# Stick-breaking attention plus gated convolution, output projection, residual and RMS normalisation

A Trainium2 kernel in Tile, and a series of changes to it. Each change is traced through the code, then its result is given.

The kernel walks one list, `pieces`: each weight piece is loaded into a `raw` tile, split into a high and a low F32R part, and used by TensorE in three matmuls per product, with seven-product block sums for the pairs in `sevens(g)`. Attention, convolution, norm and mixing of group g run as `tasks` while group g+1's weights stream: `later` gives a task a position, `run_tasks(i)` picks the smallest position not above i, and a generator's yield gives the position at which it resumes. In groups 1 to 7 a slot is the run A, B, T, U, p, q that `slot` indexes; slots 10 and 13 (`BARE`) have no p and q. ScalarE does activations and most copies, VectorE and GpSimd most of the arithmetic. Most working tiles share tags of pool `wk`, which has `bufs=1`, so the code's order of last use and next first write decides whether a slot comes free; Tile adds the waits.

## The inputs

The reference program's inputs, by name, type and shape:

~~~text
x: float32 [1, 256, 4096]
meta_tokens: float32 [16, 4096]
norm_g: float32 [1, 4096]
w_in: float32 [1, 4096, 16384]
conv_w: float32 [1, 3, 2048]
attn_norm_g: float32 [1, 2048]
conv_norm_g: float32 [1, 2048]
w_out: float32 [1, 4096, 4096]
final_norm_g: float32 [4096]
~~~

## The kernel

This version passes the check below. Parts that the changes do not touch are left out, as marked.

~~~python
import math
from contextlib import ExitStack
import concourse.bass as bass
import concourse.tile as tile
from concourse import mybir
from concourse._compat import with_exitstack
F32 = mybir.dt.float32
F32R = mybir.dt.float32r
I32 = mybir.dt.int32
AF = mybir.ActivationFunctionType
ALU = mybir.AluOpType
AX = mybir.AxisListType
P = 128
D = 4096
KC = D // P
SEQ = 256
META = 16
L = SEQ + META
XROW = 320
HEADS = 16
UNITS = 32
UNITS_PER = 16
GROUPS = 8
EPS = 1e-6
ZW = 416
NEG = -1.0e30
SEED = float(0x5F1FFFF9)
NA = 2.38924456
NB = 0.703952253
RS = -0.375 * NB
WARM = 10
LOADS, SPLITS, RING = 7, 4, 6
HELD = (1, 4, 7, 10, 13)
LENT = (2, 0, 5, 3, 8, 6, 11, 9, 14, 12, 15)
SJ = (2, 0, 1, 5, 3, 4, 8, 6, 7, 11, 9, 10, 14, 12, 13, 15)
BARE = (10, 13)
OUT_ORDERS = (
    (0, 1, 2, 3, 4, 5, 6, 7, 8, 12, 9, 14, 10, 15, 11, 13),
    (0, 1, 2, 3, 8, 4, 9, 5, 10, 6, 11, 7, 12, 14, 13, 15),
    (0, 1, 2, 8, 3, 9, 4, 10, 5, 11, 6, 12, 7, 13, 14, 15),
    (0, 1, 8, 2, 9, 3, 10, 4, 11, 5, 12, 6, 13, 7, 14, 15),
)
OUT_SJ = (8, 9, 10, 11, 12, 13)
MIXED = {(0, "A"): 1, (1, "B"): 2, (3, "A"): 3, (6, "B"): 4, (7, "B"): 6, (10, "A"): 5}
def hwid(g):
    return 384 if g == GROUPS + 3 else 512
def sevens(g):
    return OUT_SJ[1:3] if g == GROUPS else OUT_SJ if g > GROUPS else SJ if g else ()
def seven(g, j):
    return j in sevens(g)
def in_pieces():
    out, zone = [], []
    def pair(g, j):
        for q in "ABTU" if seven(g, j) else "AB":
            out.append((q, g, j))
    def block(u, b, kcs):
        for kc in kcs:
            out.append(("p", (u, b), kc))
    def blocks_of(g, pairs):
        return [(2 * g + u, b, kcs) for u, b in pairs for kcs in ((0, 1), (2, 3))]
    first = ((0, 0), (0, 1), (0, 2), (0, 3), (1, 0), (1, 1), (1, 2))
    last = ((1, 3),)
    for g in range(GROUPS):
        if g:
            for t in blocks_of(g - 1, last):
                block(*t)
        else:
            for j in range(KC // 2):
                pair(g, j)
                if 4 <= j < 13:
                    out.append(("x", j - 4))
        zone += [("R", g)] * (len(out) - len(zone))
        todo = blocks_of(g, first)
        for c, j in enumerate(sevens(g)):
            pair(g, j)
            if c not in BARE:
# ... lines 77 to 79 left out
        zone += [("S", g)] * (len(out) - len(zone))
    for i, t in enumerate(blocks_of(GROUPS - 1, last)):
        block(*t)
        if i:
            out.append(("m", 0))
    zone += [("Z", GROUPS - 1)] * (len(out) - len(zone))
    return out, zone
G0, CW0, AG0, CG0, NPAR = 0, 32, 80, 96, 112
@with_exitstack
def kernel_body(ctx, tc, xt, xin, xm, par, fg, w1, w2, out):
    nc = tc.nc
    const = ctx.enter_context(tc.tile_pool(name="const", bufs=1))
    wk = ctx.enter_context(tc.tile_pool(name="wk", bufs=1))
    wp = ctx.enter_context(tc.tile_pool(name="wp", bufs=4))
    wp.tile([P, 56], F32, name="pad_w", bufs=1)
    wk.tile([P, 46], F32, name="pad_wk")
    pp = ctx.enter_context(tc.tile_pool(name="pp", bufs=1, space=bass.MemoryType.PSUM))
    dp = ctx.enter_context(tc.tile_pool(name="dp", bufs=1, space=bass.MemoryType.DRAM))
# ... lines 98 to 100 left out
    def bank(nm, i=None):
        if i is None:
            i = free[0][turn[0] % len(free[0])]
            turn[0] += 1
        return pp.tile([P, 512], F32, tag=f"b{i}", name=nm)
    ones = wk.tile([P, P], F32, tag="zl0", name="ones")
# ... lines 107 to 110 left out
    pt = const.tile([P, NPAR], F32, name="pt")
    nc.sync.dma_start(out=pt, in_=par)
    pieces, zone = in_pieces()
    ends, fin, top = {}, {}, {}
    for i, p in enumerate(pieces):
        if p[0] == "p":
            ends[p[1]] = i
        elif p[0] in "ABTU":
            top[p[1]] = i
        if p[0] == "p" and zone[i][0] == "S":
            fin[p[1][0] // 2] = i
    n1 = len(pieces)
    for g in range(GROUPS, GROUPS + 4):
        for at_, j in enumerate(OUT_ORDERS[g - GROUPS]):
            for q in "ABTU" if seven(g, j) else "AB":
                pieces.append((q, g, j))
                if g == GROUPS and (at_, q) in MIXED:
                    pieces.append(("m", MIXED[at_, q]))
                if g == GROUPS + 1 and (at_, q) == (4, "A"):
                    pieces.append(("k", 6))
        fin[g] = len(pieces) - 1
    for kc in range(8):
        pieces.append(("o", 8, kc))
    n = len(pieces)
    real = [i for i, p in enumerate(pieces) if p[0] in "ABTUpo"]
    nth = {i: sum(k < i for k in real) for i in range(n)}
    where, c1, c2 = {}, 0, 0
    for i, p in enumerate(pieces):
        if p[0] in "pAB" and i < n1:
            where[i] = w1[c1]
            c1 += 1
# ... lines 142 to 144 left out
    sumd = {j: dp.tile([P, 2, 4, P], F32, name=f"sumd{j}") for j in LENT}
    mixd = [dp.tile([P, 4, SEQ], F32, name=f"mixd{g}") for g in range(GROUPS - 1)]
    ident = const.tile([P, P], F32, name="ident")
# ... lines 148 to 150 left out
    eight = const.tile([P, META], F32, name="eight")
# ... lines 152 to 156 left out
    at = const.tile([P, 4 * P], F32, name="at")
    nc.vector.memset(at[:, :P], 0.0)
    a3 = const.tile([META, P], F32, name="a3")
    nc.vector.memset(a3, 0.0)
    zmask = const.tile([P, L], F32, name="zmask")
# ... lines 162 to 164 left out
    half = const.tile([P, 1], F32, name="half")
    nc.vector.memset(half, 0.5)
    rstd = const.tile([P, L], F32, name="rstd")
    rstd2 = const.tile([P, SEQ + 2], F32, name="rstd2")
    rt = const.tile([P, 2], F32, name="rt")
    rq = const.tile([P, 2], F32, name="rq")
    rt2 = const.tile([P, 2], F32, name="rt2")
    fac = const.tile([P, 8], F32, name="fac")
    sq9 = const.tile([P, 9], F32, name="sq9")
# ... lines 174 to 186 left out
    def small(nm):
        return [wk.tile([P, 8], F32, tag=f"sm{i}", name=f"{nm}{i}") for i in range(3)]
    xctx = ExitStack()
    xp = xctx.enter_context(tc.tile_pool(name="xp", bufs=1, side="right"))
    xs = [xp.tile([P, 4, 2, XROW], F32R, name=f"xs{j}") for j in range(8)]
    xp.tile([P, 40], F32, name="pad_x")
    sctx = ExitStack()
    sp = sctx.enter_context(tc.tile_pool(name="sp", bufs=1))
    S = {j: sp.tile([P, 2, 4, P], F32R, name=f"sum{j}") for j in HELD}
    xr = {}
    def load_x(j, parts=1):
        t = wk.tile([P, 2, L], F32, tag="cb0" if j % 2 else "cq", name=f"xr{j}")
        for i in range(parts):
            c = slice(2 * i // parts, 2 * (i + 1) // parts)
            nc.sync.dma_start(out=t[:, c, :], in_=xt[:, 2 * j + c.start:2 * j + c.stop, :])
        xr[j] = t
# ... lines 203 to 219 left out
    def lent(j):
        return sp.tile([P, 2, 4, P], F32R, tag="lent", name=f"lent{j}", bufs=2)
    def late_sums(j):
        x = xs[j // 2][:, 2 * (j % 2):2 * (j % 2) + 2, :, META:L].bitcast(F32)
        t = wk.tile([P, 2, SEQ], F32, tag="cb1", name=f"xt{j}")
        nc.vector.tensor_tensor(out=t, in0=x[:, :, 0], in1=x[:, :, 1], op=ALU.add)
        d = lent(j)
        f = raw_sums(t, j)
        yield 3
        nc.scalar.copy(out=d[:, 0], in_=f)
        yield 1
        nc.vector.tensor_tensor(out=d[:, 1], in0=f, in1=d[:, 0].bitcast(F32), op=ALU.subtract)
        yield 1
        nc.sync.dma_start(out=sumd[j], in_=d.bitcast(F32))
    def kept_sums(d, t, j):
        f = raw_sums(t, f"o{j}", V)
        yield 1
        nc.scalar.copy(out=d[:, 0], in_=f)
        yield 1
        nc.vector.tensor_tensor(out=d[:, 1], in0=f, in1=d[:, 0].bitcast(F32), op=ALU.subtract)
    def raw_sums(t, j, v=nc.gpsimd):
        a11, a21 = t[:, 0, :P], t[:, 0, P:]
        a12, a22 = t[:, 1, :P], t[:, 1, P:]
        f = wk.tile([P, 4, P], F32, tag="u2", name=f"sf{j}", bufs=2)
        v.tensor_tensor(out=f[:, 0, :], in0=a21, in1=a22, op=ALU.subtract)
        v.tensor_tensor(out=f[:, 2, :], in0=a11, in1=a21, op=ALU.subtract)
        v.tensor_tensor(out=f[:, 1, :], in0=f[:, 0, :], in1=a11, op=ALU.subtract)
        v.tensor_tensor(out=f[:, 3, :], in0=a12, in1=f[:, 1, :], op=ALU.add)
        return f
    def token_sums(dst, t, j):
        f = raw_sums(t, j)
        nc.scalar.copy(out=dst[:, 0], in_=f)
        nc.vector.tensor_tensor(out=dst[:, 1], in0=f, in1=dst[:, 0].bitcast(F32), op=ALU.subtract)
    mixh, mixl = [], []
    def open_mix(g0):
        if g0 == 0:
            sctx.close()
        mixp = ctx.enter_context(tc.tile_pool(name=f"mixp{g0}", bufs=1))
        mixh.extend(mixp.tile([P, 4, SEQ], F32R, name=f"mixh{g}") for g in range(g0, g0 + 4))
        mixl.extend(mixp.tile([P, 4, SEQ], F32R, name=f"mixl{g}") for g in range(g0, g0 + 4))
    raws, splits, S2 = {}, {}, {}
    def load(i):
# ... lines 262 to 269 left out
        t = wp.tile([P, 1024], F32, tag="raw", name=f"raw{i}", bufs=5)
# ... lines 271 to 288 left out
    def split(i):
# ... lines 290 to 298 left out
        if p[0] in "mk":
            t = raws.pop(i).rearrange("p (a b) -> p a b", a=4)
            if p[0] == "k":
                for q in range(2):
                    S2[12 + q] = wk.tile([P, 2, 4, P], F32R, tag="cb0" if q else "cq", name=f"osum{12 + q}")
# ... lines 304 to 307 left out
            for q in range(2):
                j = 2 * p[1] + q
                if j in OUT_SJ and j < 12:
                    S2[j] = fgs["pool"].tile([P, 2, 4, P], F32R, tag=f"keep{j - 8}", name=f"osum{j}")
# ... lines 312 to 317 left out
        if n - 8 <= i < n - RING:
            h, lo = (fgs["pool"].tile([P, 1024], F32R, tag=f"keep{2 * (i - n + 8) + q}", name=f"keep{i}_{q}")
                     for q in range(2))
        else:
            h = wp.tile([P, 1024], F32R, tag="wh", name=f"wh{i}", bufs=RING)
            lo = wp.tile([P, 1024], F32R, tag="wl", name=f"wl{i}", bufs=RING)
        splits[i] = (h, lo)
        def low(c):
            nc.vector.tensor_tensor(out=lo[:, c], in0=t[:, c], in1=h[:, c].bitcast(F32), op=ALU.subtract)
# ... lines 327 to 331 left out
        if parts == 2:
            return
        if two and p[0] == "A":
            sums[p] = t
        elif two:
            s = wp.tile([P, 1024], F32, tag="tt", name=f"t{i}", bufs=1)
            sums[("T",) + p[1:]], sums[("U",) + p[1:]] = s, t
        def rest():
            if not two or p[0] == "A":
                low(slice(0, w))
                return
            a = sums.pop(("A",) + p[1:])
            c1, c2 = slice(0, hw), slice(hw, 2 * hw)
            nc.vector.tensor_tensor(out=s[:, :2 * hw].rearrange("p (a b) -> p a b", a=2),
                                    in0=a[:, :2 * hw].rearrange("p (a b) -> p a b", a=2),
                                    in1=t[:, c2].unsqueeze(1).broadcast_to([P, 2, hw]), op=ALU.add)
            nc.vector.tensor_tensor(out=t[:, c2], in0=a[:, c2], in1=s[:, c1], op=ALU.add)
            low(c1)
            nc.vector.tensor_tensor(out=t[:, c1], in0=t[:, c1], in1=t[:, c2], op=ALU.add)
        return rest
    psum = {}
    def mm_k(ps, b, k, h, lo):
        x = xs[k // 4][:, k % 4, :, :L]
        s = 0 if b < 2 else META - 2
        o = ps[:, s:L]
        nc.tensor.matmul(out=o, lhsT=h, rhs=x[:, 0, s:], start=k == 0, stop=False)
        nc.tensor.matmul(out=o, lhsT=h, rhs=x[:, 1, s:], start=False, stop=False)
        nc.tensor.matmul(out=o, lhsT=lo, rhs=x[:, 0, s:], start=False, stop=k == KC - 1)
    def mm_p(key, j, a, h, lo):
        o = psum[key][:, :hwid(key[0])]
        last = left[key] == 1
        nc.tensor.matmul(out=o, lhsT=a[1], rhs=h, start=key not in begun, stop=False)
        begun.add(key)
        nc.tensor.matmul(out=o, lhsT=a[0], rhs=h, start=False, stop=False)
        nc.tensor.matmul(out=o, lhsT=a[0], rhs=lo, start=False, stop=last)
        left[key] -= 1
    begun, left = set(), {}
    D11, D12, D21, D22, P1, P5, P7, P6 = range(8)
    USES = {"A": (P1, D12), "B": (D11,), "T": (P5, P7), "U": (D21, P6)}
    def works(i):
        _, g, j = pieces[i]
        lo_, hi_ = slice(0, hwid(g)), slice(hwid(g), 2 * hwid(g))
        def a(t, kk):
            k = 2 * j + kk
            if g >= GROUPS:
                return [m[k // 4][:, k % 4, t * P:(t + 1) * P] for m in (mixh, mixl)]
            return [xs[k // 4][:, k % 4, q, META + t * P:META + (t + 1) * P] for q in range(2)]
        if not seven(g, j):
            return {"A": ((D11, a(0, 0), lo_), (D21, a(1, 0), lo_), (D12, a(0, 1), hi_), (D22, a(1, 1), hi_)),
                    "B": ((D11, a(0, 1), lo_), (D21, a(1, 1), lo_), (D12, a(0, 0), hi_), (D22, a(1, 0), hi_))}
        def s(q):
            t = (S2 if g >= GROUPS else S)[j]
            return [t[:, 0, q - 1], t[:, 1, q - 1]]
        return {"A": ((D12, s(4), hi_), (P1, a(0, 0), lo_)), "B": ((D11, a(0, 1), lo_),),
                "T": ((P5, s(1), lo_), (P7, s(3), hi_)), "U": ((D21, a(1, 1), lo_), (P6, s(2), hi_))}
    for q, g, j in (p for p in pieces if p[0] in "ABTU"):
        for o in USES[q] if seven(g, j) else (D11, D21, D12, D22):
            left[g, o] = left.get((g, o), 0) + 1
    def mm_in(i):
        p = pieces[i]
        if p[0] in "xmk":
            return
# ... lines 394 to 407 left out
    def block_bank(i):
        kind, g = zone[i]
        (u, b), d = pieces[i][1], 4 * (g % 2)
        if kind == "R":
            return d + 2
        if kind == "Z":
            return d
        return d + D22 if g else (4, 5, 6, 0, 1, 2, 4)[4 * u + b]
    def spare(i):
        kind, g = zone[i] if i < n1 else ("Z", GROUPS - 1)
        d = 4 * (g % 2)
        if kind == "R":
            return [d + 3, 7 - d] if g else [7]
        if kind == "Z":
            return [d + 3, d + 1, d + 2]
        return [d + D22] if g else [7]
    tasks, now = [], [0]
    def later(at, fn, *args):
        tasks.append((at, fn, args))
    def run_tasks(i):
        while True:
            ready = [t for t in tasks if t[0] <= i]
            if not ready:
                return
            t = min(ready, key=lambda t: t[0])
            tasks.remove(t)
            g = t[2] if t[1] is None else t[1](*t[2])
            if g is not None:
                k = next(g, None)
                if k is not None:
                    tasks.append((after(i, k) if k else i, None, g))
    V, A, G, T = nc.vector, nc.scalar, nc.gpsimd, nc.tensor
    def finish_stats():
        sst = wk.tile([P, 8], F32, tag="sm3", name="sst")
        V.tensor_reduce(out=sst[:, 0:1], in_=sq9[:, 0:4], axis=AX.X, op=ALU.add)
        V.tensor_reduce(out=sst[:, 1:2], in_=sq9[:, 4:8], axis=AX.X, op=ALU.add)
        V.tensor_copy(out=sst[:, 2:3], in_=sq9[:, 8:9])
        rep = wk.tile([P, 3, P], F32, tag="u2", name="rep", bufs=2)
        for i in range(3):
            V.tensor_scalar(out=rep[:, i, :], in0=ones, scalar1=sst[:, i:i + 1], scalar2=None, op0=ALU.mult)
        ss = bank("ss_x")
        T.matmul(out=ss[:, :META], lhsT=rep[:, 2, :], rhs=eight, start=True, stop=True)
        T.matmul(out=ss[:, META:META + P], lhsT=rep[:, 0, :], rhs=ident, start=True, stop=True)
        T.matmul(out=ss[:, META + P:L], lhsT=rep[:, 1, :], rhs=ident, start=True, stop=True)
        x, y, t = (wk.tile([P, L], F32, tag=q, name=f"st{q}", bufs=2 if q == "u2" else 1) for q in ("u2", "zl0", "kT1"))
        u = rsqrt_raw(ss[:, :L], 32, EPS, x, y, t)
        V.tensor_scalar(out=rstd, in0=u, scalar1=RS, scalar2=None, op0=ALU.mult)
        V.tensor_tensor(out=rstd2, in0=rstd[:, META - 2:], in1=rstd[:, META - 2:], op=ALU.mult)
        u = rsqrt_raw(sst[:, :2], D, EPS, *(q[:, :2] for q in small("rt")))
        V.tensor_scalar(out=rt, in0=u, scalar1=RS, scalar2=None, op0=ALU.mult)
        V.tensor_scalar(out=rq, in0=rt, scalar1=1.0 / math.sqrt(P), scalar2=None, op0=ALU.mult)
        V.tensor_tensor(out=rt2, in0=rt, in1=rt, op=ALU.mult)
        for q in range(4):
            V.tensor_scalar(out=fac[:, 2 * q:2 * q + 2], in0=rt if q < 2 else rt2, scalar1=RS, scalar2=None,
                            op0=ALU.mult)
    def blocks(dst, src, n, i, engines):
        d = dst.rearrange("p (c x) -> p c x", c=n)
        s = src.rearrange("p (c x) -> p c x", c=n)
        for j in range(4):
            e = engines[(i + j) % len(engines)]
            e(out=d[32 * j:32 * j + 32, :, 32 * i:32 * i + 32], in_=s[32 * i:32 * i + 32, :, 32 * j:32 * j + 32])
    cy = {}
    def k_block(u, src):
        kt = wk.tile([P, L], F32, tag=f"kT{u % 2}", name=f"kT{u}")
        V.tensor_tensor(out=kt, in0=src, in1=rstd, op=ALU.mult)
        hd[u, "k"] = kt
    def v_block(u, src, at_, at2):
        vt = wk.tile([P, 448], F32, tag="zm", name=f"vt{u}")
        G.memset(vt[:, L:L + META], 0.0)
        V.tensor_tensor(out=vt[:, :L], in0=src, in1=rstd, op=ALU.mult)
        def vtrans():
            y = wk.tile([P, 416], F32, tag="zs", name=f"yv{u}")
            V.transpose(out=y[:, :L + META], in_=vt[:, :L + META])
            later(at2, vcopies, y)
        def vcopies(y):
            vv = wk.tile([P, 2 * P], F32, tag=f"vv{u % 2}", name=f"vv{u}")
            for i, k in enumerate((0, 1, 1, 1) if u < 2 else (0, 0, "p", 1) if u % 2 else (0, 0, "p", "p")):
                if k:
                    yield k
                blocks(vv, y[:, :2 * P], 2, i, (A.copy,))
            yield 1 if u < 2 else 0 if u % 2 else "p"
            v3 = wk.tile([META, P], F32, tag=f"v3{u % 2}", name=f"v3{u}")
            for i in range(4):
                A.copy(out=v3[:, 32 * i:32 * i + 32], in_=y[32 * i:32 * i + META, 2 * P:2 * P + 32])
            hd[u, "v"] = (vv, v3)
        later(at_, vtrans)
    def c_block(u, src):
        c = wk.tile([P, SEQ + 2], F32, tag="cc", name=f"cc{u}")
        V.tensor_tensor(out=c, in0=src, in1=rstd2, op=ALU.mult)
        hd[u, "c"] = c
    def h_block(u, src, at_):
        c = hd.pop((u, "c"))
        V.tensor_tensor(out=c, in0=src, in1=c, op=ALU.mult)
        def conv():
            y = wk.tile([P, SEQ], F32, tag=f"cy{u % 2}", name=f"cy{u}")
            w = [pt[:, CW0 + 3 * u + i:CW0 + 3 * u + i + 1] for i in range(3)]
            A.mul(out=y, in_=c[:, 0:SEQ], mul=w[0])
            yield "p"
            V.scalar_tensor_tensor(out=y, in0=c[:, 1:SEQ + 1], scalar=w[1], in1=y, op0=ALU.mult, op1=ALU.add)
            V.scalar_tensor_tensor(out=y, in0=c[:, 2:SEQ + 2], scalar=w[2], in1=y, op0=ALU.mult, op1=ALU.add)
            cy[u] = y
        later(at_, conv)
    def plain_block(u, b, e):
        ps = psum.pop((u, b, "p"))
        if b == 0:
            k_block(u, ps[:, :L])
        elif b == 1:
            g = u // 2
            v_block(u, ps[:, :L], *((after(e, 1), after(e, 2)) if not g else
                                    ((slot(g, 14, "p"), slot(g + 1, 1, "U")) if u < 15 else (slot(g, 13, "U"), slot(g, 14, "U"))) if u % 2 else
                                    (slot(g, 8, "p"), slot(g, 9, "U"))))
        elif b == 2:
            c_block(u, ps[:, META - 2:L])
        else:
            h_block(u, ps[:, META - 2:L], slot(u // 2 + 1, 0, "p") if u % 2 and u < 15 else
                    slot(u // 2, 11, "U") if u % 2 == 0 and u else after(e, 1 if u else 8))
    gr = {}
    def evict(g):
        s = gr[g] = {}
        cq = s["cq"] = wk.tile([P, 2, 512], F32, tag="cq", name=f"cq{g}")
        cb = s["cb"] = wk.tile([P, 2, 512], F32, tag=f"cb{g % 2}", name=f"cb{g}")
        d11, d21, d12 = (psum.pop((g, q)) for q in (D11, D21, D12))
        if g:
            p1, p5, p7, p6 = (psum.pop((g, q)) for q in (P1, P5, P7, P6))
            A.copy(out=cq[:, 0], in_=p1)
            for o, x, y, op in ((cb[:, 0], p6, cq[:, 0], ALU.add), (cq[:, 1], p7, cb[:, 0], ALU.add),
                                (cq[:, 0], d11, cq[:, 0], ALU.add), (cb[:, 1], p5, cq[:, 1], ALU.subtract),
                                (cq[:, 1], d21, cq[:, 1], ALU.add), (cb[:, 0], p5, cb[:, 0], ALU.subtract),
                                (cb[:, 0], d12, cb[:, 0], ALU.add)):
                V.tensor_tensor(out=o, in0=x, in1=y, op=op)
        else:
            for x, o in ((d11, cq[:, 0]), (d21, cq[:, 1]), (d12, cb[:, 0]), (psum.pop((g, D22)), cb[:, 1])):
                A.copy(out=o, in_=x)
        for c, q in (("cq", "h"), ("cb", "c")):
            v = s[c].rearrange("p t (u w x) -> p t u w x", u=2, w=2)
            s[q] = v[:, :, :, 0, :], v[:, :, :, 1, :]
    def silu(g, q):
        z = gr[g][q][1]
        s = wk.tile([P, 2, 2, P], F32, tag="u2", name=f"sg{q}{g}", bufs=2)
        for t in range(2):
            A.activation(out=s[:, t], in_=z[:, t], func=AF.Sigmoid, scale=rt[:, t:t + 1])
            G.tensor_tensor(out=z[:, t], in0=z[:, t], in1=s[:, t], op=ALU.mult)
    def conv_out(g):
        bb, z = gr[g]["c"]
        for t in range(2):
            G.tensor_tensor(out=z[:, t], in0=z[:, t], in1=bb[:, t], op=ALU.mult)
            for u in range(2):
                y = cy[2 * g + u].rearrange("p (t x) -> p t x", t=2)
                G.tensor_tensor(out=z[:, t, u], in0=z[:, t, u], in1=y[:, t], op=ALU.mult)
    def squares(g, q):
        y = gr[g][q][1]
        if "ss" not in gr[g]:
            gr[g]["ss"] = wk.tile([P, 8], F32, tag="sm3", name=f"ss{g}")
        ss = gr[g]["ss"]
        j = wk.tile([P, P], F32, tag="junk", name=f"j{q}{g}")
        f = 0 if q == "h" else 4
        for t in range(2):
            for u in range(2):
                c = f + 2 * u + t
                A.activation(out=j, in_=y[:, t, u], func=AF.Square, scale=(rt if q == "h" else rt2)[:, t:t + 1],
                             accum_out=ss[:, c:c + 1])
    def norm(g):
        ss = gr[g]["ss"]
        r = rsqrt_raw(ss, P, EPS, *small(f"n{g}_"))
        V.tensor_tensor(out=ss, in0=r, in1=fac, op=ALU.mult)
        for f, q in ((0, "h"), (4, "c")):
            if q == "h":
                yield "B"
            y = gr[g][q][1]
            for t in range(2):
                for u in range(2):
                    c = f + 2 * u + t
                    A.mul(out=y[:, t, u], in_=y[:, t, u], mul=ss[:, c:c + 1])
    def mix_t(g, q, u, o):
        y = gr[g][q][1]
        for t in range(2):
            T.transpose(out=o[:, t * P:(t + 1) * P], in_=y[:, t, u], identity=ident)
    def mix_out(g, q, us, o):
        m0 = 0 if q == "h" else 2
        gc = AG0 if q == "h" else CG0
        if g < GROUPS - 1:
            for i, u in enumerate(us):
                m = wk.tile([P, SEQ], F32, tag="u2", name=f"mf{q}{g}_{u}", bufs=2)
                A.mul(out=m, in_=o[:, i * SEQ:(i + 1) * SEQ], mul=pt[:, gc + 2 * g + u:gc + 2 * g + u + 1])
                A.dma_start(out=mixd[g][:, m0 + u, :], in_=m)
            return
        for eng in (A, V):
            for i, u in enumerate(us):
                p = o[:, i * SEQ:(i + 1) * SEQ]
                gn = pt[:, gc + 2 * g + u:gc + 2 * g + u + 1]
                h, lo = mixh[g][:, m0 + u, :], mixl[g][:, m0 + u, :]
                if eng is A:
                    A.mul(out=h, in_=p, mul=gn)
                else:
                    V.scalar_tensor_tensor(out=lo, in0=p, scalar=gn, in1=h.bitcast(F32), op0=ALU.mult, op1=ALU.subtract)
    def q_t(g):
        q = gr[g]["h"][0]
        o = bank(f"qT{g}", free[0][0] if g < GROUPS - 1 else free[0][2])
        for u in range(2):
            for t in range(2):
                c = (2 * u + t) * P
                T.transpose(out=o[:, c:c + P], in_=q[:, t, u], identity=ident)
        yield 1
        A.copy(out=q, in_=o.rearrange("p (u t x) -> p t u x", u=2, t=2))
    def scores(g):
        q = gr[g]["h"][0]
        z, zm, l = {}, {}, {}
        for u in range(2):
# ... lines 616 to 618 left out
            T.matmul(out=z[u][:, 144:ZW], lhsT=q[:, 1, u], rhs=kt, start=True, stop=True)
        yield 1
        for u in range(2):
            zm[u] = (wk.tile([P, 512], F32, tag="u2", name=f"zm{g}_{u}", bufs=2) if u else
                     wk.tile([P, 448], F32, tag="zm", name=f"zm{g}_{u}"))[:, :ZW]
            l[u] = wk.tile([P, 448], F32, tag=f"zl{u}", name=f"zl{g}_{u}")[:, :ZW]
            V.scalar_tensor_tensor(out=zm[u][:, :144], in0=z[u][:, :144], scalar=rq[:, 0:1], in1=zmask[:, P:],
                                   op0=ALU.mult, op1=ALU.add)
            V.scalar_tensor_tensor(out=zm[u][:, 144:], in0=z[u][:, 144:ZW], scalar=rq[:, 1:2], in1=zmask,
                                   op0=ALU.mult, op1=ALU.add)
            A.activation(out=l[u], in_=zm[u], func=AF.Abs)
        for u in range(2):
            A.activation(out=l[u], in_=l[u], func=AF.Tanh, scale=0.5)
        yield 1 if g == GROUPS - 1 else "U"
        for u in range(2):
            A.activation(out=l[u], in_=l[u], func=AF.Ln, scale=0.5, bias=half)
            gr[g]["z", u] = zm[u], l[u]
    def weights(g, u):
        zm, l = gr[g].pop(("z", u))
        s = wk.tile([P, 416], F32, tag="zs", name=f"zs{g}_{u}")
        A.activation(out=s, in_=zm, func=AF.Relu)
        yield "p"
        for c, n in ((0, 144), (144, L)):
            V.tensor_tensor_scan(out=l[:, c:c + n][:, ::-1], data0=s[:, c:c + n][:, ::-1],
                                 data1=l[:, c:c + n][:, ::-1], initial=0.0, op0=ALU.add, op1=ALU.subtract)
        V.tensor_tensor(out=s, in0=zm, in1=l, op=ALU.subtract)
        yield "p" if u else "U"
        za = wk.tile([P, 512], F32, tag="u2", name=f"za{g}_{u}", bufs=2) if u else wk.tile([P, 448], F32, tag="zm", name=f"za{g}_{u}")
        za = za[:, :448]
# ... lines 648 to 650 left out
        A.activation(out=za[:, :P], in_=s[:, 272:400], func=AF.Exp)
        A.activation(out=za[:, 3 * P:3 * P + META], in_=s[:, P:P + META], func=AF.Exp)
        A.activation(out=za[:, 3 * P + 32:3 * P + 32 + META], in_=s[:, 400:], func=AF.Exp)
        gr[g]["za", u] = za
    def trans(g, u):
        za = gr[g].pop(("za", u))
        y = wk.tile([P, 448], F32, tag=f"zl{u}", name=f"ya{g}_{u}")
        V.transpose(out=y, in_=za)
        last = g == GROUPS - 1
        for i in range(4):
            if i != 1 and not (last and i == 3):
                yield 1 if last else "UUpU"[i]
            blocks(at[:, P:], y[:, :3 * P], 3, i, (A.copy, V.tensor_copy) if last else (A.copy,))
        A.copy(out=at[:META, P - META:P], in_=y[96:96 + META, 400:416])
        A.copy(out=a3[:, P - META:], in_=y[96:96 + META, 432:448])
    def po_mm(g, u, o):
        vv, v3 = hd[2 * g + u, "v"]
        T.matmul(out=o[:, :P], lhsT=at[:, 2 * P:3 * P], rhs=vv[:, :P], start=True, stop=False)
        T.matmul(out=o[:, :P], lhsT=at[:, :P], rhs=vv[:, P:], start=False, stop=True)
        T.matmul(out=o[:, P:SEQ], lhsT=at[:, 3 * P:], rhs=vv[:, :P], start=True, stop=False)
        T.matmul(out=o[:, P:SEQ], lhsT=at[:, P:2 * P], rhs=vv[:, P:], start=False, stop=False)
        T.matmul(out=o[:, P:SEQ], lhsT=a3, rhs=v3, start=False, stop=True)
    def po_out(g, u, o):
        gt = gr[g]["h"][1][:, :, u]
        V.tensor_tensor(out=gt, in0=o[:, :SEQ].rearrange("p (t x) -> p t x", t=2), in1=gt, op=ALU.mult)
    def conv_t(us):
        o = bank(f"ct{us[0]}")
        for n, u in enumerate(us):
            for t in range(2):
                T.transpose(out=o[:, n * SEQ + t * P:n * SEQ + (t + 1) * P], in_=cy[u][:, t * P:(t + 1) * P], identity=ident)
        yield 1
        for n, u in enumerate(us):
            A.copy(out=cy[u], in_=o[:, n * SEQ:(n + 1) * SEQ])
    def po(g, u):
        o = bank(f"po{g}_{u}")
        po_mm(g, u, o)
        yield 1
        po_out(g, u, o)
    def mix(g, q):
        o = bank(f"mx{q}{g}")
        for u in range(2):
            mix_t(g, q, u, o[:, u * SEQ:(u + 1) * SEQ])
        if q == "c" or g == GROUPS - 1:
            yield 1
        mix_out(g, q, (0, 1), o)
    def after(i, k):
        if k in ("B", "U", "p"):
            return next((j for j in range(i + 1, min(i + 12, n1)) if pieces[j][0] == k and (k != "p" or pieces[j][2] % 2 == 0)),
                        after(i, 1))
        return real[min(nth[i] + k, len(real) - 1)]
    def slot(g, c, q="B"):
        i = pieces.index(("A", g, sevens(g)[c]))
        return i + "ABTUpq".index(q)
    def plan_group(g):
        f = fin[g]
        e = ends[2 * g + 1, 3]
        end = g == GROUPS - 1
        later(after(f, 1), silu, g, "h")
        later(after(f, 2), q_t, g)
        later(after(f, 2), silu, g, "c")
        later(after(f, 4), scores, g)
        if not end:
            at_ = lambda c, q: slot(g + 1, c, q)
            later(at_(2, "U"), weights, g, 0)
            later(at_(3, "p"), weights, g, 1)
            later(at_(3, "p"), trans, g, 0)
            later(at_(4, "B"), conv_t, (2 * g, 2 * g + 1))
            later(at_(4, "U"), conv_out, g)
            later(at_(6, "B"), po, g, 0)
            later(at_(6, "T"), trans, g, 1)
            later(at_(7, "U"), squares, g, "c")
            later(at_(8, "B"), po, g, 1)
            later(at_(8, "U"), squares, g, "h")
            later(at_(9, "p"), norm, g)
            later(at_(13, "B"), mix, g, "h")
            later(at_(13, "U"), mix, g, "c")
            return
        later(after(f, 7), weights, g, 0)
        later(after(f, 10), weights, g, 1)
        later(after(f, 10), trans, g, 0)
        later(after(e, 5), conv_t, (2 * g, 2 * g + 1))
        later(after(e, 7), conv_out, g)
        later(after(f, 13), po, g, 0)
        later(after(f, 13), trans, g, 1)
        later(after(f, 17), po, g, 1)
        later(after(f, 17), squares, g, "c")
        later(after(f, 19), squares, g, "h")
        later(after(f, 20), norm, g)
        later(after(f, 22), mix, g, "h")
        later(after(f, 23), mix, g, "c")
    res, fgs, acc, sqs = [], {}, [], []
    def open_tail():
        hd["w_out"] = True
        xctx.close()
        open_mix(4)
        tp = ctx.enter_context(tc.tile_pool(name="tp", bufs=1, side="right"))
        res.extend(tp.tile([P, D], F32, name=f"res{t}") for t in range(2))
        acc.extend(tp.tile([P, 1], F32, name=f"acc{t}") for t in range(2))
        sqs.extend(tp.tile([P, 1], F32, name=f"sq{t}") for t in range(4))
        fgs["pool"] = tp
        for q in range(4):
            tp.tile([P, 1024], F32R, tag=f"keep{q}", name=f"none{q}")
        tp.tile([P, 22], F32, name="pad_k")
    def cols(nb):
        return (nb * 512, 512) if nb < 6 else (3072 + (nb - 6) * 384, 384 if nb < 8 else 256)
    def load_res(nb):
        c, w = cols(nb)
        for t in range(2):
            nc.sync.dma_start(out=res[t][:, c:c + w], in_=xin[t * P:(t + 1) * P, c:c + w])
        if nb % 2 == 0:
            fgs["tile"] = wk.tile([P, 1024], F32, tag="cb1", name=f"fg{nb}")
        o = 512 * (nb % 2)
        f = fgs["tile"][:, o:o + w]
        nc.sync.dma_start(out=f, in_=fg[:, c:c + w].broadcast_to([P, w]))
        fgs[nb] = f
    def out_sums(g):
        c, hw = 1024 * (g - GROUPS), hwid(g)
        p1, p5, p7, p6 = (psum.pop((g, q))[:, :hw] for q in (P1, P5, P7, P6))
        (r11, r12), (r21, r22) = ([res[t][:, c + hw * q:c + hw * q + hw] for q in range(2)] for t in range(2))
        s = wk.tile([P, 512], F32, tag="u2", name=f"os{g}", bufs=2)[:, :hw]
# ... lines 771 to 773 left out
        V.tensor_tensor(out=r12, in0=p5, in1=r12, op=ALU.add)
        V.tensor_tensor(out=r12, in0=r12, in1=s, op=ALU.subtract)
        V.tensor_tensor(out=s, in0=p7, in1=s, op=ALU.add)
        V.tensor_tensor(out=r22, in0=p5, in1=r22, op=ALU.add)
        V.tensor_tensor(out=r21, in0=r21, in1=s, op=ALU.add)
        V.tensor_tensor(out=r22, in0=r22, in1=s, op=ALU.subtract)
    def mm_out(i, ts):
        _, nb, kc = pieces[i]
        wh, wl = splits[i]
        _, w = cols(nb)
# ... lines 784 to 787 left out
        for t in ts:
            for kk in range(nm):
                m = nm * kc + kk
                h = wh[:, kk * w:(kk + 1) * w]
                lo = wl[:, kk * w:(kk + 1) * w]
                o = psum["o", nb, t][:, :w]
                mh = mixh[m // 4][:, m % 4, t * P:(t + 1) * P]
                ml = mixl[m // 4][:, m % 4, t * P:(t + 1) * P]
                T.matmul(out=o, lhsT=ml, rhs=h, start=m == 0, stop=False)
                T.matmul(out=o, lhsT=mh, rhs=h, start=False, stop=False)
                T.matmul(out=o, lhsT=mh, rhs=lo, start=False, stop=m == UNITS - 1)
    def out_block(nb, t):
        c, w = cols(nb)
        r = res[t][:, c:c + w]
        y = wk.tile([P, 512], F32, tag="u2", name=f"y{nb}_{t}", bufs=2)[:, :w]
# ... lines 803 to 810 left out
        if 0 < nb < 8:
            later(after(now[0], 2 * (nb % 2) + t + 1), add_up, nb, t, q)
    def out_blocks(g):
        nb = 2 * (g - GROUPS)
        for q, b, t in ((D11, 0, 0), (D12, 1, 0), (D21, 0, 1), (D22, 1, 1)):
            psum["o", nb + b, t] = psum.pop((g, q))
        for b in range(2):
            for t in range(2):
                out_block(nb + b, t)
    def add_up(nb, t, q):
        V.tensor_tensor(out=acc[t], in0=acc[t], in1=q, op=ALU.add)
        if nb == 7:
            V.tensor_scalar(out=acc[t], in0=acc[t], scalar1=1.0 / D, scalar2=EPS, op0=ALU.mult, op1=ALU.add)
    def finish(t):
        x, xb, y, ys, u = (const.tile([P, 1], F32, name=f"fin{t}_{i}") for i in range(5))
        v = nc.vector
        v.scalar_tensor_tensor(out=x, in0=sqs[t], scalar=1.0 / D, in1=acc[t], op0=ALU.mult, op1=ALU.add)
        v.tensor_scalar(out=y.bitcast(I32), in0=x.bitcast(I32), scalar1=-0.5, scalar2=SEED,
                        op0=ALU.mult, op1=ALU.add)
        v.tensor_scalar(out=xb, in0=x, scalar1=NB * NB, scalar2=None, op0=ALU.mult)
        v.tensor_scalar(out=u, in0=y, scalar1=y, scalar2=x, op0=ALU.mult, op1=ALU.mult)
        v.tensor_scalar(out=y, in0=u, scalar1=-NA, scalar2=y, op0=ALU.add, op1=ALU.mult)
# ... lines 833 to 845 left out
    load_x0 = wk.tile([P, 2, L], F32, tag="cq", name="xr0")
# ... lines 847 to 856 left out
    def lows():
        while rest:
            rest.pop(0)()
# ... lines 860 to 940 left out
def kernel(**inputs):
# ... lines 942 to 978 left out
    args = [nc.dram_tensor(n, a.shape, mybir.dt.from_np(a.dtype), kind="ExternalInput").ap()
            for n, a in arrays.items()]
    o = nc.dram_tensor("out", (SEQ, D), F32, kind="ExternalOutput").ap()
# ... lines 982 to 986 left out
~~~

## The check

Each version is built for the chip and then run in the instruction-level simulator with its race detector on. The run must end, and the outputs must be finite and agree with the reference within bounds. A version can fail by a data race (a PSUM bank conflict among them), a semaphore race, a deadlock, NaN or inf, wrong values, a read of memory that it has not written, or a refusal by the build. The simulator fills memory that was never written with NaN and refuses most reads of bytes that still belong to an earlier tile. Tile gives a tile its slot at its first write; tiles of one tag take their slots in the order in which the code first writes them, while other ready work may be reordered; a deadlock over slots is found when the kernel is built.

## Change 1, to the kernel above

~~~diff
--- before.py
+++ after.py
@@ -37,7 +37,7 @@
 OUT_ORDERS = (
     (0, 1, 2, 3, 4, 5, 6, 7, 8, 12, 9, 14, 10, 15, 11, 13),
     (0, 1, 2, 3, 8, 4, 9, 5, 10, 6, 11, 7, 12, 14, 13, 15),
-    (0, 1, 2, 8, 3, 9, 4, 10, 5, 11, 6, 12, 7, 13, 14, 15),
+    (0, 1, 8, 2, 9, 3, 10, 4, 11, 5, 12, 6, 13, 7, 14, 15),
     (0, 1, 8, 2, 9, 3, 10, 4, 11, 5, 12, 6, 13, 7, 14, 15),
 )
 OUT_SJ = (8, 9, 10, 11, 12, 13)
@@ -435,7 +435,7 @@
             if g is not None:
                 k = next(g, None)
                 if k is not None:
-                    tasks.append((after(i, k) if k else i, None, g))
+                    tasks.append((after(i, k), None, g))
     V, A, G, T = nc.vector, nc.scalar, nc.gpsimd, nc.tensor
     def finish_stats():
         sst = wk.tile([P, 8], F32, tag="sm3", name="sst")
@@ -481,11 +481,11 @@
             later(at2, vcopies, y)
         def vcopies(y):
             vv = wk.tile([P, 2 * P], F32, tag=f"vv{u % 2}", name=f"vv{u}")
-            for i, k in enumerate((0, 1, 1, 1) if u < 2 else (0, 0, "p", 1) if u % 2 else (0, 0, "p", "p")):
+            for i, k in enumerate((0, 1, 1, 1) if u < 2 else (0, 0, "p", "U") if u % 2 else (0, 0, "p", "p")):
                 if k:
                     yield k
                 blocks(vv, y[:, :2 * P], 2, i, (A.copy,))
-            yield 1 if u < 2 else 0 if u % 2 else "p"
+            yield 1 if u < 2 else "p" if u % 2 else "U"
             v3 = wk.tile([META, P], F32, tag=f"v3{u % 2}", name=f"v3{u}")
             for i in range(4):
                 A.copy(out=v3[:, 32 * i:32 * i + 32], in_=y[32 * i:32 * i + META, 2 * P:2 * P + 32])
@@ -514,13 +514,13 @@
         elif b == 1:
             g = u // 2
             v_block(u, ps[:, :L], *((after(e, 1), after(e, 2)) if not g else
-                                    ((slot(g, 14, "p"), slot(g + 1, 1, "U")) if u < 15 else (slot(g, 13, "U"), slot(g, 14, "U"))) if u % 2 else
-                                    (slot(g, 8, "p"), slot(g, 9, "U"))))
+                                    (slot(g, 13, "U"), slot(g + 1, 0, "U") if u < 15 else slot(g, 14, "U")) if u % 2 else
+                                    (slot(g, 8, "p"), slot(g, 10, "U"))))
         elif b == 2:
             c_block(u, ps[:, META - 2:L])
         else:
-            h_block(u, ps[:, META - 2:L], slot(u // 2 + 1, 0, "p") if u % 2 and u < 15 else
-                    slot(u // 2, 11, "U") if u % 2 == 0 and u else after(e, 1 if u else 8))
+            h_block(u, ps[:, META - 2:L], slot(u // 2 + 1, 1, "U") if u % 2 and u < 15 else
+                    slot(u // 2, 8, "U") if u % 2 == 0 and u else after(e, 1 if u else 8))
     gr = {}
     def evict(g):
         s = gr[g] = {}
@@ -562,6 +562,8 @@
         j = wk.tile([P, P], F32, tag="junk", name=f"j{q}{g}")
         f = 0 if q == "h" else 4
         for t in range(2):
+            if t and q == "c":
+                yield "U"
             for u in range(2):
                 c = f + 2 * u + t
                 A.activation(out=j, in_=y[:, t, u], func=AF.Square, scale=(rt if q == "h" else rt2)[:, t:t + 1],
@@ -572,7 +574,7 @@
         V.tensor_tensor(out=ss, in0=r, in1=fac, op=ALU.mult)
         for f, q in ((0, "h"), (4, "c")):
             if q == "h":
-                yield "B"
+                yield "U"
             y = gr[g][q][1]
             for t in range(2):
                 for u in range(2):
@@ -585,21 +587,17 @@
     def mix_out(g, q, us, o):
         m0 = 0 if q == "h" else 2
         gc = AG0 if q == "h" else CG0
-        if g < GROUPS - 1:
-            for i, u in enumerate(us):
+        for i, u in enumerate(us):
+            p = o[:, i * SEQ:(i + 1) * SEQ]
+            gn = pt[:, gc + 2 * g + u:gc + 2 * g + u + 1]
+            if g < GROUPS - 1:
                 m = wk.tile([P, SEQ], F32, tag="u2", name=f"mf{q}{g}_{u}", bufs=2)
-                A.mul(out=m, in_=o[:, i * SEQ:(i + 1) * SEQ], mul=pt[:, gc + 2 * g + u:gc + 2 * g + u + 1])
+                A.mul(out=m, in_=p, mul=gn)
                 A.dma_start(out=mixd[g][:, m0 + u, :], in_=m)
-            return
-        for eng in (A, V):
-            for i, u in enumerate(us):
-                p = o[:, i * SEQ:(i + 1) * SEQ]
-                gn = pt[:, gc + 2 * g + u:gc + 2 * g + u + 1]
+            else:
                 h, lo = mixh[g][:, m0 + u, :], mixl[g][:, m0 + u, :]
-                if eng is A:
-                    A.mul(out=h, in_=p, mul=gn)
-                else:
-                    V.scalar_tensor_tensor(out=lo, in0=p, scalar=gn, in1=h.bitcast(F32), op0=ALU.mult, op1=ALU.subtract)
+                A.mul(out=h, in_=p, mul=gn)
+                V.scalar_tensor_tensor(out=lo, in0=p, scalar=gn, in1=h.bitcast(F32), op0=ALU.mult, op1=ALU.subtract)
     def q_t(g):
         q = gr[g]["h"][0]
         o = bank(f"qT{g}", free[0][0] if g < GROUPS - 1 else free[0][2])
@@ -629,7 +627,7 @@
             A.activation(out=l[u], in_=zm[u], func=AF.Abs)
         for u in range(2):
             A.activation(out=l[u], in_=l[u], func=AF.Tanh, scale=0.5)
-        yield 1 if g == GROUPS - 1 else "U"
+        yield 1
         for u in range(2):
             A.activation(out=l[u], in_=l[u], func=AF.Ln, scale=0.5, bias=half)
             gr[g]["z", u] = zm[u], l[u]
@@ -690,12 +688,11 @@
         o = bank(f"mx{q}{g}")
         for u in range(2):
             mix_t(g, q, u, o[:, u * SEQ:(u + 1) * SEQ])
-        if q == "c" or g == GROUPS - 1:
-            yield 1
+        yield 1
         mix_out(g, q, (0, 1), o)
     def after(i, k):
-        if k in ("B", "U", "p"):
-            return next((j for j in range(i + 1, min(i + 12, n1)) if pieces[j][0] == k and (k != "p" or pieces[j][2] % 2 == 0)),
+        if k in ("U", "p"):
+            return next((j for j in range(i + 1, min(i + 12, n1)) if pieces[j][0] == k and (k == "U" or pieces[j][2] % 2 == 0)),
                         after(i, 1))
         return real[min(nth[i] + k, len(real) - 1)]
     def slot(g, c, q="B"):
@@ -718,10 +715,10 @@
             later(at_(4, "U"), conv_out, g)
             later(at_(6, "B"), po, g, 0)
             later(at_(6, "T"), trans, g, 1)
-            later(at_(7, "U"), squares, g, "c")
+            later(at_(7, "p"), squares, g, "c")
             later(at_(8, "B"), po, g, 1)
-            later(at_(8, "U"), squares, g, "h")
-            later(at_(9, "p"), norm, g)
+            later(at_(9, "U"), squares, g, "h")
+            later(at_(11, "p"), norm, g)
             later(at_(13, "B"), mix, g, "h")
             later(at_(13, "U"), mix, g, "c")
             return
~~~

This change reorders one row of `OUT_ORDERS`, moves the positions and yields of `vtrans`, `vcopies`, `conv`, `squares`, `norm` and `mix`, and merges the `mix_out` loops. Two things are to be checked: whether every copy out of `yv{u}` in `vcopies` precedes the next first write under tag `zs`, and whether both halves of `squares` have filled `ss` before `norm` reads it.

Tag `zs` has one slot. An even unit u = 2g above 0 runs `vtrans` at slot 8 "p" and copies at 10 "U" (two groups), 11 "p" and 12 "p"; its last yield puts the `v3` copies at 13 "U". The odd unit's `vtrans` first writes `yv{u+1}` at 13 "U" too. `min` keeps the first of equals: the resumption was appended at 12 "p", the odd `vtrans` only after block (u+1, 1), whose last piece is 12 "q". So the copies come first. Odd units from 3 to 13 copy in group g+1 at 0 "U", 0 "p" and 1 "U", then `v3` at 1 "p"; `weights` writes `zs{g}_0` at 2 "U". Unit 15 ends at slot 15 "p", before `after(f, 7)`.

`squares` "c" writes columns 4 and 6 at 7 "p", 5 and 7 at 8 "U"; "h" writes 0 to 3 at 9 "U"; `norm` reads at 11 "p". `jc{g}` is finished before `jh{g}` starts. The last group uses f+17, f+18, f+19 and f+20. `conv` first writes `cy{u}` at 8 "U" of group g for even u above 0 and at 1 "U" of group g+1 for odd u below 15; `conv_out` has read that tag's earlier tile by 4 "U" of group g.

The new `OUT_ORDERS` row still names 0 to 15 once each.

Verdict: it passes the check.

Result: the version passed the check.

## Change 2, on top of change 1

~~~diff
--- before.py
+++ after.py
@@ -435,7 +435,7 @@
             if g is not None:
                 k = next(g, None)
                 if k is not None:
-                    tasks.append((after(i, k), None, g))
+                    tasks.append((after(i, k) if k else i, None, g))
     V, A, G, T = nc.vector, nc.scalar, nc.gpsimd, nc.tensor
     def finish_stats():
         sst = wk.tile([P, 8], F32, tag="sm3", name="sst")
@@ -481,11 +481,11 @@
             later(at2, vcopies, y)
         def vcopies(y):
             vv = wk.tile([P, 2 * P], F32, tag=f"vv{u % 2}", name=f"vv{u}")
-            for i, k in enumerate((0, 1, 1, 1) if u < 2 else (0, 0, "p", "U") if u % 2 else (0, 0, "p", "p")):
+            for i, k in enumerate((0, 1, 1, 1) if u < 2 else (0, 0, "p", 1) if u % 2 else (0, 0, "p", "p")):
                 if k:
                     yield k
                 blocks(vv, y[:, :2 * P], 2, i, (A.copy,))
-            yield 1 if u < 2 else "p" if u % 2 else "U"
+            yield 1 if u < 2 else 0 if u % 2 else "p"
             v3 = wk.tile([META, P], F32, tag=f"v3{u % 2}", name=f"v3{u}")
             for i in range(4):
                 A.copy(out=v3[:, 32 * i:32 * i + 32], in_=y[32 * i:32 * i + META, 2 * P:2 * P + 32])
@@ -514,13 +514,13 @@
         elif b == 1:
             g = u // 2
             v_block(u, ps[:, :L], *((after(e, 1), after(e, 2)) if not g else
-                                    (slot(g, 13, "U"), slot(g + 1, 0, "U") if u < 15 else slot(g, 14, "U")) if u % 2 else
-                                    (slot(g, 8, "p"), slot(g, 10, "U"))))
+                                    ((slot(g, 14, "p"), slot(g + 1, 1, "U")) if u < 15 else (slot(g, 13, "U"), slot(g, 14, "U"))) if u % 2 else
+                                    (slot(g, 8, "p"), slot(g, 9, "U"))))
         elif b == 2:
             c_block(u, ps[:, META - 2:L])
         else:
-            h_block(u, ps[:, META - 2:L], slot(u // 2 + 1, 1, "U") if u % 2 and u < 15 else
-                    slot(u // 2, 8, "U") if u % 2 == 0 and u else after(e, 1 if u else 8))
+            h_block(u, ps[:, META - 2:L], slot(u // 2 + 1, 0, "p") if u % 2 and u < 15 else
+                    slot(u // 2, 11, "U") if u % 2 == 0 and u else after(e, 1 if u else 8))
     gr = {}
     def evict(g):
         s = gr[g] = {}
@@ -562,8 +562,6 @@
         j = wk.tile([P, P], F32, tag="junk", name=f"j{q}{g}")
         f = 0 if q == "h" else 4
         for t in range(2):
-            if t and q == "c":
-                yield "U"
             for u in range(2):
                 c = f + 2 * u + t
                 A.activation(out=j, in_=y[:, t, u], func=AF.Square, scale=(rt if q == "h" else rt2)[:, t:t + 1],
@@ -627,7 +625,7 @@
             A.activation(out=l[u], in_=zm[u], func=AF.Abs)
         for u in range(2):
             A.activation(out=l[u], in_=l[u], func=AF.Tanh, scale=0.5)
-        yield 1
+        yield 1 if g == GROUPS - 1 else "U"
         for u in range(2):
             A.activation(out=l[u], in_=l[u], func=AF.Ln, scale=0.5, bias=half)
             gr[g]["z", u] = zm[u], l[u]
@@ -715,10 +713,10 @@
             later(at_(4, "U"), conv_out, g)
             later(at_(6, "B"), po, g, 0)
             later(at_(6, "T"), trans, g, 1)
-            later(at_(7, "p"), squares, g, "c")
+            later(at_(7, "U"), squares, g, "c")
             later(at_(8, "B"), po, g, 1)
-            later(at_(9, "U"), squares, g, "h")
-            later(at_(11, "p"), norm, g)
+            later(at_(8, "U"), squares, g, "h")
+            later(at_(9, "p"), norm, g)
             later(at_(13, "B"), mix, g, "h")
             later(at_(13, "U"), mix, g, "c")
             return
~~~

This change lets a yield of 0 resume at the same piece, moves `vtrans`, `vcopies`, `conv`, `squares` and `norm` to other slots, and makes `squares` one undivided step. Two things are to be checked: whether `vcopies` finishes reading `yv{u}` before `weights` first writes `zs{g}_0`, and whether all eight columns of `ss` are written before `norm` reads them.

`yv{u}` and `zs{g}_0` share tag `zs`, one slot. For odd u from 3 to 13, `vcopies` starts at `slot(g + 1, 1, "U")` with two groups of `A.copy`; "p" puts the third at 1 "p" and the yield of 1 the fourth at 1 "q". The last yield is 0, and `after(i, k) if k else i` keeps the generator at 1 "q", where the `v3` copies end the reads. `weights` first writes `zs{g}_0` at 2 "U", four pieces on. Unit 15 ends at slot 14 "q", before `after(f, 7)`. Even units above 0 copy at 9 "U", 9 "p" and, slot 10 being bare, 11 "p", then `v3` at 12 "p"; `yv{u+1}` starts at 14 "p", or 13 "U" for unit 15.

`squares` no longer yields. "c" writes columns 4 to 7 of `ss` at 7 "U" and finishes its `junk` tile there; "h" writes 0 to 3 at 8 "U", after `po_out` at 8 "T". `norm` reads `ss` at 9 "p", scales at 10 "U", and `mix` starts at 13 "B".

Verdict: it passes the check.

Result: the version passed the check.

## Change 3, on top of change 2

~~~diff
--- before.py
+++ after.py
@@ -481,7 +481,7 @@
             later(at2, vcopies, y)
         def vcopies(y):
             vv = wk.tile([P, 2 * P], F32, tag=f"vv{u % 2}", name=f"vv{u}")
-            for i, k in enumerate((0, 1, 1, 1) if u < 2 else (0, 0, "p", 1) if u % 2 else (0, 0, "p", "p")):
+            for i, k in enumerate((0, 1, 1, 1) if u < 2 else (0, 0, "p", "U") if u % 2 else (0, 0, "p", "p")):
                 if k:
                     yield k
                 blocks(vv, y[:, :2 * P], 2, i, (A.copy,))
@@ -514,7 +514,7 @@
         elif b == 1:
             g = u // 2
             v_block(u, ps[:, :L], *((after(e, 1), after(e, 2)) if not g else
-                                    ((slot(g, 14, "p"), slot(g + 1, 1, "U")) if u < 15 else (slot(g, 13, "U"), slot(g, 14, "U"))) if u % 2 else
+                                    (slot(g, 14, "p"), slot(g + 1, 1, "U") if u < 15 else slot(g, 14, "U")) if u % 2 else
                                     (slot(g, 8, "p"), slot(g, 9, "U"))))
         elif b == 2:
             c_block(u, ps[:, META - 2:L])
@@ -562,6 +562,8 @@
         j = wk.tile([P, P], F32, tag="junk", name=f"j{q}{g}")
         f = 0 if q == "h" else 4
         for t in range(2):
+            if t and q == "c":
+                yield "U"
             for u in range(2):
                 c = f + 2 * u + t
                 A.activation(out=j, in_=y[:, t, u], func=AF.Square, scale=(rt if q == "h" else rt2)[:, t:t + 1],
@@ -713,7 +715,7 @@
             later(at_(4, "U"), conv_out, g)
             later(at_(6, "B"), po, g, 0)
             later(at_(6, "T"), trans, g, 1)
-            later(at_(7, "U"), squares, g, "c")
+            later(at_(7, "p"), squares, g, "c")
             later(at_(8, "B"), po, g, 1)
             later(at_(8, "U"), squares, g, "h")
             later(at_(9, "p"), norm, g)
~~~

This change splits the "c" call of `squares` at a "U" piece and starts it later, makes odd-unit `vcopies` wait for a "U", and moves unit 15's `vtrans`. Two things are to be checked: whether the last copies from `yv{u}` precede the first write of `zs{g}_0`, and whether the "c" tile under tag `junk` is finished before the "h" tile's first write.

For odd u from 3 to 13, `vcopies` starts at `slot(g + 1, 1, "U")`, does its third group at 1 "p", and now yields "U", which is 2 "U". `later(at_(2, "U"), weights, g, 0)` stands there already and is older in `tasks`, so `min` runs it first: the Relu into `zs{g}_0` precedes the last copies from `yv{u}` under a one-slot tag. This is a fault, but units 0 and 1 use other steps, so it first arises for unit 3, at slot 2 of group 2.

The `junk` tag also has one slot. For group 0, `squares` "c" starts at slot 7 "p" of group 1, issues two ACTIVATEs into `jc0`, and yields "U": five pieces on, 8 "U". `squares` "h" is planned at 8 "U" and was appended by `plan_group` earlier, so it runs first. Its first ACTIVATE into `jh0` needs the slot; `jc0` keeps it until two more ACTIVATEs, which stand behind that one in ScalarE's code order. Each side waits for the other, a group before the `zs` fault is reached.

Verdict: it deadlocks.

Result: the version deadlocked.

~~~text
DeadlockException: Deadlock detected!
Tile jh0_3185 (needed by I-3186, InstActivation from kernel.py::569) is waiting for a slot of tag 'junk' of pool 'wk' (bufs=1); all of that tag's slots are held by jc0_3100.
Tile raw137_3290 (needed by I-3291, InstDMACopy from kernel.py::287) is waiting for a slot of tag 'raw' of pool 'wp' (bufs=5); all of that tag's slots are held by raw128_3136, raw131_3173, raw132_3196, raw133_3231, raw134_3261.
If the tiles on a line above must be live at the same time, raise bufs= for their tag or give some of them another tag.
  line 979, in kernel: with tile.TileContext(nc) as tc:
~~~

## Change 4, on top of change 2

~~~diff
--- before.py
+++ after.py
@@ -562,6 +562,8 @@
         j = wk.tile([P, P], F32, tag="junk", name=f"j{q}{g}")
         f = 0 if q == "h" else 4
         for t in range(2):
+            if t and q == "c":
+                yield "U"
             for u in range(2):
                 c = f + 2 * u + t
                 A.activation(out=j, in_=y[:, t, u], func=AF.Square, scale=(rt if q == "h" else rt2)[:, t:t + 1],
~~~

This change makes the "c" call of `squares` pause before its second token half and resume at the next "U" piece. Two things are to be checked: whether the last write of the "c" call's `junk` tile precedes the first write of the "h" call's tile under that tag, and whether every column of `ss` is written before `norm` reads it.

`squares` takes `j` under tag `junk` of `wk`, one slot. For g = 0 the "c" call starts at slot 7 "U" of group 1, issues the two ACTIVATEs of t = 0 into `jc0`, and yields "U". `after` skips p, q, A, B and T and returns slot 8 "U". `later(at_(8, "U"), squares, g, "h")` names the same piece.

Both entries then have equal positions, and `min(ready, key=lambda t: t[0])` returns the earlier in the list. `plan_group` appended the "h" call together with the "c" call; the resumption was appended only at slot 7. So "h" is issued first. Its first ACTIVATE into `jh0` needs the only slot, `jc0` holds it until the two ACTIVATEs of t = 1, and these come behind that first one in ScalarE's code order. The holder cannot finish and the waiter cannot start.

For `ss` the order is right: columns 4 and 6 at 7 "U", 0 to 3, 5 and 7 at 8 "U", and `norm` at 9 "p". The build stops at `junk`.

Verdict: it deadlocks.

Result: the version deadlocked.

~~~text
DeadlockException: Deadlock detected!
Tile jh0_3185 (needed by I-3186, InstActivation from kernel.py::569) is waiting for a slot of tag 'junk' of pool 'wk' (bufs=1); all of that tag's slots are held by jc0_3061.
Tile raw137_3290 (needed by I-3291, InstDMACopy from kernel.py::287) is waiting for a slot of tag 'raw' of pool 'wp' (bufs=5); all of that tag's slots are held by raw128_3136, raw131_3173, raw132_3196, raw133_3231, raw134_3261.
If the tiles on a line above must be live at the same time, raise bufs= for their tag or give some of them another tag.
  line 979, in kernel: with tile.TileContext(nc) as tc:
~~~

## Change 5, on top of change 2

~~~diff
--- before.py
+++ after.py
@@ -514,7 +514,7 @@
         elif b == 1:
             g = u // 2
             v_block(u, ps[:, :L], *((after(e, 1), after(e, 2)) if not g else
-                                    ((slot(g, 14, "p"), slot(g + 1, 1, "U")) if u < 15 else (slot(g, 13, "U"), slot(g, 14, "U"))) if u % 2 else
+                                    (slot(g, 14, "p"), slot(g + 1, 1, "U") if u < 15 else slot(g, 14, "U")) if u % 2 else
                                     (slot(g, 8, "p"), slot(g, 9, "U"))))
         elif b == 2:
             c_block(u, ps[:, META - 2:L])
~~~

This change moves unit 15's `vtrans` from the "U" of slot 13 to the "p" of slot 14, leaving its `vcopies` position and the other units' positions as they were. Two things are to be checked: whether unit 15's `vcopies` is issued only after `vtrans` has written `yv15`, and whether its copies from `yv15` all precede the first write of `zs7_0`.

For u = 15 the pair is now `slot(7, 14, "p")` for `vtrans` and `slot(7, 14, "U")` for `vcopies`, so the second position lies one piece before the first. But `later(at2, vcopies, y)` is a statement inside `vtrans`, after `V.transpose`. `vcopies` therefore enters `tasks` only at 14 "p", where `t[0] <= i` already holds, and the same `run_tasks` call picks it up. Its reads follow the write of `yv15`.

Its first two groups of copies are at 14 "p". The yield of "p" skips 14 "q", whose kc is odd, and gives 15 "p"; the yield of 1 gives 15 "q", and the yield of 0 leaves the `v3` copies at 15 "q". That piece is `fin[7]`. `weights` first writes `zs7_0` at `after(f, 7)`, seven real pieces on, so the one `zs` slot is free. On the other side, `yv14` was last read at 12 "p", before `vtrans`. `vt15` is read at 14 "p", before `scores` at `after(f, 4)` leads to `zm7_0`, and `hd[15, "v"]` is set before `po` at `after(f, 17)`.

Verdict: it passes the check.

Result: the version passed the check.

## Change 6, on top of change 2

~~~diff
--- before.py
+++ after.py
@@ -481,7 +481,7 @@
             later(at2, vcopies, y)
         def vcopies(y):
             vv = wk.tile([P, 2 * P], F32, tag=f"vv{u % 2}", name=f"vv{u}")
-            for i, k in enumerate((0, 1, 1, 1) if u < 2 else (0, 0, "p", 1) if u % 2 else (0, 0, "p", "p")):
+            for i, k in enumerate((0, 1, 1, 1) if u < 2 else (0, 0, "p", "U") if u % 2 else (0, 0, "p", "p")):
                 if k:
                     yield k
                 blocks(vv, y[:, :2 * P], 2, i, (A.copy,))
~~~

This change makes `vcopies` of odd units above 1 wait for the next "U" piece, not the next real piece, before its fourth group of copies. Two things are to be checked: whether all copies from `yv{u}`, those into `v3{u}` included, precede the first write of `zs{g}_0` by `weights`, and whether `hd[u, "v"]` is set before `po_mm` reads it.

`yv{u}` and `zs{g}_0` share tag `zs` of `wk`, one slot. Units 0 and 1 use other steps, so the first unit touched is 3, with g = 1. Its `vcopies` does two groups at slot 1 "U" of group 2 and the third at 1 "p". The yield of "U" there passes q, A, B and T and gives 2 "U". `plan_group(1)` has put `weights` for head 0 at that same piece.

Positions being equal, `min` returns the older entry. `weights` was planned with `silu`, before slot 0; the resumption was appended at 1 "p". So the Relu ACTIVATE into `zs1_0` is issued first and needs the slot. `yv3` holds it until eight more `A.copy`: four of the fourth group and four into `v33`. All eight stand behind the Relu in ScalarE's code order, so neither can proceed. The later steps of `weights`, which read `zm1_0` to write `s`, stay stuck as well.

`hd[3, "v"]` would be set at 2 "U", ahead of `po` at 8 "B"; that order is right, but it is never reached.

Verdict: it deadlocks.

Result: the version deadlocked.

~~~text
DeadlockException: Deadlock detected!
Tile za1_0_4536 (needed by I-4537, InstMemset from kernel.py::644) is waiting for a slot of tag 'zm' of pool 'wk' (bufs=1); all of that tag's slots are held by zm1_0_4133.
Tile zs1_0_4414 (needed by I-4415, InstActivation from kernel.py::635) is waiting for a slot of tag 'zs' of pool 'wk' (bufs=1); all of that tag's slots are held by yv3_3822.
Tile raw197_4524 (needed by I-4525, InstDMACopy from kernel.py::287) is waiting for a slot of tag 'raw' of pool 'wp' (bufs=5); all of that tag's slots are held by raw188_4371, raw191_4402, raw192_4429, raw193_4465, raw194_4495.
If the tiles on a line above must be live at the same time, raise bufs= for their tag or give some of them another tag.
  line 977, in kernel: with tile.TileContext(nc) as tc:
~~~
